# A change to a kernel

A Trainium2 kernel in raw Bass. Each change is traced through the code before it is run; then its result is given, and at the end why.

## The inputs

From the reference program:

~~~python
D_MODEL = 1024
BATCH = 1
SEQ = 256
DEPTH = 1
DEC_BATCH = 8
DEC_SEQ = 4
PAST_LEN = 2048
PAGE_SIZE = 128
D_MIX = D_MODEL
D_RET = D_MIX // 2
D_MOBA = D_MIX - D_RET
RET_HEADS = 4
RET_DK = D_RET // RET_HEADS
RET_DV = D_RET // RET_HEADS
RET_CHUNK = 128
MOBA_HEADS = 8
MOBA_HD = D_MOBA // MOBA_HEADS
MOBA_BLOCK = 256
MOBA_TOPK = 3
MOBA_Q_BLOCK = 64
N_EXPERTS = 32
TOP_K = 4
D_FF = D_MODEL
SWIGLU_LIMIT = 7.0
SWIGLU_ALPHA = 1.702
ROPE_BASE = 10000.0
EPS = 1e-5
D_IN = 4 * D_RET + 3 * D_MOBA
SPLIT_POINTS = (D_RET, 2 * D_RET, 3 * D_RET, 4 * D_RET, 4 * D_RET + D_MOBA, 4 * D_RET + 2 * D_MOBA)
NEG = -1e30
kernel_name = 'hymba_retention_moba_moe_step'
_drawn_inputs = setup_inputs
def setup_inputs(seed: int = 0) -> dict:
    key = jax.random.key(seed)
    ks = jax.random.split(key, 18)
    f32 = jnp.float32
    n_pages = PAST_LEN // PAGE_SIZE
    n_used = DEC_BATCH * n_pages
    n_phys = n_used + n_used // 4
    def nrm(k, shape, s):
        return jax.random.normal(k, shape, f32) * s
    return {
        'x_prompt': nrm(ks[0], (BATCH, SEQ, D_MODEL), 1.0),
        'x_sample': nrm(ks[1], (DEC_BATCH, DEC_SEQ, D_MODEL), 1.0),
        'cache_k': nrm(ks[2], (DEPTH, n_phys, PAGE_SIZE, MOBA_HEADS, MOBA_HD), 1.0),
        'cache_v': nrm(ks[3], (DEPTH, n_phys, PAGE_SIZE, MOBA_HEADS, MOBA_HD), 1.0),
        'state_ret': nrm(ks[4], (DEPTH, DEC_BATCH, RET_HEADS, RET_DK, RET_DV), 0.3),
        'page_table': jax.random.permutation(ks[5], n_phys)[:n_used].reshape(DEC_BATCH, n_pages).astype(jnp.int32),
        'norm1_g': 1.0 + nrm(ks[6], (DEPTH, D_MODEL), 0.02),
        'w_in': nrm(ks[7], (DEPTH, D_MODEL, D_IN), D_MODEL ** -0.5),
        'ret_norm_g': 1.0 + nrm(ks[8], (DEPTH, D_RET), 0.02),
        'w_out': nrm(ks[9], (DEPTH, D_MIX, D_MODEL), D_MIX ** -0.5),
        'norm2_g': 1.0 + nrm(ks[10], (DEPTH, D_MODEL), 0.02),
        'router_w': nrm(ks[11], (DEPTH, D_MODEL, N_EXPERTS), D_MODEL ** -0.5),
        'router_b': nrm(ks[12], (DEPTH, N_EXPERTS), 0.01),
        'w_gate_up': nrm(ks[13], (DEPTH, N_EXPERTS, D_MODEL, 2 * D_FF), D_MODEL ** -0.5),
        'b_gate_up': nrm(ks[14], (DEPTH, N_EXPERTS, 2 * D_FF), 0.01),
        'w_down': nrm(ks[15], (DEPTH, N_EXPERTS, D_FF, D_MODEL), D_FF ** -0.5),
        'b_down': nrm(ks[16], (DEPTH, N_EXPERTS, D_MODEL), 0.01),
        'final_norm_g': 1.0 + nrm(ks[17], (D_MODEL,), 0.02),
    }
def setup_inputs(seed=0):
    import zlib
    import numpy as np
    out = dict(_drawn_inputs(seed))
    spreads = {}
    factors = {'b_gate_up': 8.0, 'b_down': 8.0, 'final_norm_g': 2.853}
    for name, (base, spread) in spreads.items():
        noise = np.random.default_rng([zlib.crc32(name.encode()), seed]).standard_normal(out[name].shape)
        drawn = base * np.exp(spread * noise) if base else spread * noise
        out[name] = __import__('jax').numpy.asarray(drawn.astype(out[name].dtype))
    for name, factor in factors.items():
        out[name] = (out[name] * factor).astype(out[name].dtype)
    return out
~~~

## The kernel

This version passes the check below. Parts that the changes do not touch are left out, as marked.

~~~python
from contextlib import ExitStack
import numpy as np
import concourse.bass as bass
from concourse import mybir
F32 = mybir.dt.float32
I32 = mybir.dt.int32
U32 = mybir.dt.uint32
ALU = mybir.AluOpType
ACT = mybir.ActivationFunctionType
AXX = mybir.AxisListType.X
P = 128
D = 1024
KC = D // P
LP = 256
NS = 32
SEQS = 8
PAGES = 16
TILES = 3
TOK = LP + NS
COLS = (P, P, NS)
E = 32
F2 = 2048
SLOTS = 64
PAIRS = E // 2
ROUNDS = -(-TOK // SLOTS)
EXTRA = 18
RING = 9
WSLOT = 4096
# ... lines 29 to 34 stand in the diff
EPS = 1e-5
RH = 4
MH = 8
SCALE = 64 ** -0.5
# ... lines 39 to 57 left out
    half = 64
# ... lines 59 to 101 left out
    table, at = {"late": (first_late, 0)}, 0
# ... lines 103 to 129 left out
def build_kernel(nc, t, table, outs):
    with ExitStack() as ctx:
        def sem(name):
            return ctx.enter_context(nc.semaphore(name))
# ... lines 134 to 137 left out
        psum = ctx.enter_context(nc.psum_tensor("psum", [P, 8, 512], F32))
        def at(start, *dims):
            flat = arena[:, start:start + int(np.prod(dims))]
            if len(dims) == 1:
                return flat
            names = "abcd"[:len(dims)]
            return flat.rearrange(f"p ({' '.join(names)}) -> p {' '.join(names)}",
                                  **dict(zip(names, dims)))
# ... lines 146 to 161 left out
        def const(name):
            a, n = table[name]
            return consts[:, a:a + n]
        ident = const("ident")
# ... lines 166 to 169 left out
        stat = at(cur, 64); cur += 64
# ... lines 171 to 189 left out
        HT = cur; cur += 2304
# ... lines 191 to 198 left out
        SR = cur; cur += 4096
# ... lines 200 to 204 left out
        MX = cur; cur += 2304
# ... lines 206 to 223 left out
        SLOT_AT = [WSLOT * place for place in PLACE] + [Q]
        assert len(SLOT_AT) == RING and MX == Q + 3328
        gate_slot = [at(a, 2, F2) for a in SLOT_AT]
        down_slot = [at(a, 4, D) for a in SLOT_AT]
# ... lines 228 to 236 left out
        v_blk = at(DN, SEQS, P)
        y = at(SR, TILES, D)
        f_gain = at(SR + 3072, D)
# ... lines 240 to 245 stand in the diff
        xt = at(HT, KC, P)
        g_sb = at(HT + 1024, 512)
        l_sb = at(HT + 1536, 512)
        sg_sb = at(PT, 512)
        a_sb = at(PT + 512, 512)
        at_sb = mv_s.rearrange("p (q t) -> p q t", q=4)
        at_last = at(HT, 4, P)
# ... lines 253 to 258 stand in the diff
        assert 2048 + 2 * TILES * (E + 2) <= 2304
        squares = at(HT, D)
        def token_sum(tile):
            a, b = TAIL_BANKS[tile]
            return psum[:, a:b + 1, :]
        y_out = hn
# ... lines 265 to 280 left out
        before = at(RW + 154, 2, 64)
# ... lines 282 to 290 left out
        iota, earlier = late_const("iota"), late_const("earlier")
# ... lines 292 to 301 left out
        w_dn = t["w_down"][0]
# ... lines 303 to 305 left out
        BLOCKS = [4, 5, 6, 0, 1, 2, 3]
        SLOT = [0, 1, 2, 0, 1, 2, 0]
        late_in, st2_stored = sem("late_in"), sem("st2_stored")
        consts_in, tables_in, gains_in, pages_in, router_in, block0_half = map(sem, (
            "consts_in", "tables_in", "gains_in", "pages_in", "router_in", "block0_half"))
        x_in = [sem(f"x_in{i}") for i in range(TILES)]
        win_in = [sem(f"win_in{i}") for i in range(3)]
        v_in = [sem(f"v_in{i}") for i in range(3)]
        k_in = [sem(f"k_in{i}") for i in range(4)]
        v_rows_ready = sem("v_rows_ready")
        k_rows_ready, k_trans, k_scored = map(sem, ("k_rows_ready", "k_trans", "k_scored"))
        qt_ready, qk_zero, qk_ready, q_own_ready, o_recip = map(sem, (
            "qt_ready", "qk_zero", "qk_ready", "q_own_ready", "o_recip"))
        state_in, y_in, y_s_in, fg_in, bias_in = map(sem, ("state_in", "y_in", "y_s_in", "fg_in", "bias_in"))
        a_full, a_empty, d_full, d_empty = map(sem, ("a_full", "a_empty", "d_full", "d_empty"))
        act_step, dve_step, pool_step = map(sem, ("act_step", "dve_step", "pool_step"))
        zeroed = sem("zeroed")
        x_rms, x_rstd, x_scaled = map(sem, ("x_rms", "x_rstd", "x_scaled"))
        own_full, own_ready = sem("own_full"), sem("own_ready")
        s_evac = sem("s_evac")
        soft_bias, probs_ready, own_probs = map(sem, ("soft_bias", "probs_ready", "own_probs"))
        v_used = sem("v_used")
        o_evac = [sem(f"o_evac{i}") for i in range(2)]
        p_bias, p_exp, p_probs = map(sem, ("p_bias", "p_exp", "p_probs"))
        mvs_ready, mk_stored, mv_stored = map(sem, ("mvs_ready", "mk_stored", "mv_stored"))
        rot_done, kdec_ready, qdec_ready, vblk_ready = map(sem, (
            "rot_done", "kdec_ready", "qdec_ready", "vblk_ready"))
        state_new, state_stored, st2_ready = map(sem, ("state_new", "state_stored", "st2_ready"))
        sig_ready, std_ready, ret_ready = map(sem, ("sig_ready", "std_ready", "ret_ready"))
        wo_full, y_zero, y_ready, y_std, y_rstd, hn_ready = map(sem, (
            "wo_full", "y_zero", "y_ready", "y_std", "y_rstd", "hn_ready"))
        lg_full, d4_ready, e4_ready, gates_ready, rank_full = map(sem, (
            "lg_full", "d4_ready", "e4_ready", "gates_ready", "rank_full"))
        gt_full, rank_ready, moe_zero = map(sem, ("gt_full", "rank_ready", "moe_zero"))
        over_ready, work_ready = sem("over_ready"), sem("work_ready")
        wt_in = [sem(f"wt_in{i}") for i in range(RING)]
        w_used, u_read, esel_ready, hn_copied, quarters_ready = map(sem, (
            "w_used", "u_read", "esel_ready", "hn_copied", "quarters_ready"))
        glu_ready, sigm_ready, a_ready, at_full, at_ready, out_ready = map(sem, (
            "glu_ready", "sigm_ready", "a_ready", "at_full", "at_ready", "out_ready"))
        comb_full, comb_added, sgt_full, sgt_ready = map(sem, (
            "comb_full", "comb_added", "sgt_full", "sgt_ready"))
        lin_ready, selg_eq, qdm_zero = sem("lin_ready"), sem("selg_eq"), sem("qdm_zero")
        sel_ready, selg_ready, xt_full, xt_high, xt_ready = map(sem, (
            "sel_ready", "selg_ready", "xt_full", "xt_high", "xt_ready"))
        picked_ready = sem("picked_ready")
# ... lines 352 to 359 stand in the diff
            for semaphore, value in marks:
                engine.wait_ge(semaphore, value)
        def extra_pairs(engine):
# ... lines 363 to 370 left out
        def _(pe):
            A = Ring((0, 1), a_full, a_empty)
            V = Ring((2, 3), d_full, d_empty)
            mm, tr = nc.tensor.matmul, nc.tensor.transpose
# ... lines 375 to 777 left out
            def count(tile, lhs, src, **flags):
                return mm(psum[:, 6, E * tile:E * (tile + 1)], lhs, picked[:, src, :],
                          skip_group_check=True, **flags)
# ... lines 781 to 794 left out
            def gather(n, kk, first=False):
                pe.wait_ge(sel_ready, n + 1)
                home, at_col = (FIRST_XT, 0) if first and kk else ((6, 7), 2 * P * kk)
                for m in range(2):
# ... lines 799 to 804 left out
                    for bank in range(2):
                        cols = slice(512 * bank + 256 * kk + m, 512 * bank + 256 * (kk + 1), 2)
                        o = psum[:, home[bank], at_col + P * m:at_col + P * (m + 1)]
                        rows = slice(NS * bank, NS * (bank + 1))
                        last = mm(o, hn[rows, 2, cols], sel[rows, 2].rearrange("p a b -> p (a b)"),
                                  start=False, stop=True, skip_group_check=True)
                if kk == 1:
                    last.then_inc(xt_full, 1)
# ... lines 813 to 822 stand in the diff
                    else:
                        for j in range(4):
                            last = mm(psum[NS * j:NS * (j + 1), 3, 0:256], sgt[:, 2 * P:2 * P + NS],
                                      out2[:, 256 * j:256 * (j + 1)], start=True, stop=True)
                    last.then_inc(comb_full, 1)
            def bias(n, e):
                pe.wait_ge(u_read, n * 2 + (e + 1))
                for b, g in ((0, 0), (1, 1), (0, 1), (1, 0)):
                    mm(psum[64 * g:64 * (g + 1), b, :], esel[E * b:E * (b + 1), e, :],
                       bgu[E * b:E * (b + 1), g, :], start=True, stop=False, skip_group_check=True)
            def turn_a(n, e):
                pe.wait_ge(a_ready, n * 2 + (e + 1))
# ... lines 835 to 852 stand in the diff
                              skip_group_check=True)
                for j in range(4):
                    last = mm(psum[NS * j:NS * (j + 1), 0, 0:256], sgt[:, 2 * P:2 * P + NS],
                              out2[:, 256 * j:256 * (j + 1)], start=False, stop=True,
# ... lines 857 to 866 stand in the diff
                pe.wait_ge(esel_ready, n + 1)
                bias(n, 0)
                pe.wait_ge(xt_ready, n + 1)
                for e in range(2):
                    lhs = slice(SLOTS * e, SLOTS * (e + 1))
                    for kk in range(4):
# ... lines 873 to 875 left out
                        pe.wait_ge(wt_in[slot], value)
                        for m in range(2):
                            for b in range(2):
                                for g in range(2):
                                    c = 1024 * g + 512 * b
                                    last = mm(psum[64 * g:64 * (g + 1), b, :], xt[:, 2 * kk + m, lhs],
                                              gate_slot[slot][:, m, c:c + 512], start=False,
                                              stop=kk == 3 and m == 1, skip_group_check=True)
                        last.then_inc(w_used, 1)
# ... lines 885 to 894 stand in the diff
                                      selg[:, tile].rearrange("p a b -> p (a b)"), ident)
                        last.then_inc(sgt_full, 1)
                    else:
                        if ahead:
                            pe.wait_ge(sgt_ready, n + 2)
# ... lines 900 to 903 left out
                        pe.wait_ge(comb_added, n * 5 + 5)
                    pe.wait_ge(at_ready, n * 2 + (e + 1))
                    pe.wait_ge(out_ready, n * 2 + (e + 1))
                    for q in range(2):
                        slot, value = landed(PARTS * e + 4 + q)
                        pe.wait_ge(wt_in[slot], value)
# ... lines 910 to 915 left out
                        last.then_inc(w_used, 1)
            def last_pair(n, landed):
                pe.wait_ge(xt_ready, n + 1)
                pe.wait_ge(esel_ready, n + 1)
                def gates(e):
                    lhs = slice(SLOTS * e, SLOTS * (e + 1))
                    for kk in range(4):
                        slot, value = landed(4 * e + kk)
                        pe.wait_ge(wt_in[slot], value)
                        for m in range(2):
                            for b in range(2):
                                for g in range(2):
                                    c = 1024 * g + 512 * b
                                    last = mm(psum[64 * g:64 * (g + 1), 6 * e + b, :], xt[:, 2 * kk + m, lhs],
                                              gate_slot[slot][:, m, c:c + 512], start=False,
                                              stop=kk == 3 and m == 1, skip_group_check=True)
# ... lines 932 to 944 stand in the diff
                                      a_t[:, m, SLOTS * q:SLOTS * (q + 1)],
                                      down_slot[slot][:, m, 512 * g:512 * (g + 1)],
                                      start=q == 0 and m == 0, stop=q == 1 and m == 3)
                    last.then_inc(w_used, 1)
                bias(n, 0)
# ... lines 950 to 978 stand in the diff
            gather(0, 1, True)
            pe.wait_ge(gates_ready, 1)
            for tile in range(3):
                last = tr(psum[0:E, 2, P * tile:P * (tile + 1)], gates[:, tile, 0:E], ident)
            last.then_inc(gt_full, 1)
            pe.wait_ge(bias_in, 48)
            pe.sem_inc(out_ready, 1)
            pe.sem_inc(sgt_full, 1)
            def in_turn(i, half):
                return lambda part: ((12 * half + part) % RING, i * 64 + 16 * ((12 * half + part) // RING + 1))
            def in_extra(n):
                return lambda part: (part % RING, n * 32 + (16 * (part // RING) - 144)) if part % RING < 3 else \
                    (part, n * 16 + 96)
# ... lines 992 to 1014 stand in the diff
            chain = [0]
            def link(ins):
                chain[0] += 1
                ins.then_inc(act_step, 1)
                act.wait_ge(act_step, chain[0])
            def copy(out, in_, scale=1.0):
                return nc.scalar.activation(out, in_, ACT.Copy, scale=scale)
# ... lines 1022 to 1047 left out
            def square(tile):
                r = COLS[tile]
                act.wait_ge(x_in[tile], 16)
                link(nc.scalar.activation(at(MX, D)[0:r], x_sb[0:r, tile, :], ACT.Square,
                                          accum_out=stat[0:r, tile:tile + 1]))
            def square_root(tiles):
                nc.scalar.activation(stat[:, 3 + tiles.start:3 + tiles.stop], stat[:, tiles], ACT.Sqrt,
                                     scale=1.0 / D, bias=const("eps")).then_inc(x_rms, 1)
# ... lines 1056 to 1075 left out
            def probabilities(g):
                act.wait_ge(soft_bias, g + 1)
                for b in range(8):
                    s = s_raw[:, g, 256 * b:256 * (b + 1)]
                    ins = nc.scalar.activation(s, s, ACT.Exp, bias=sm[:, g, 24 + b:25 + b],
                                               scale=SCALE, accum_out=sm[:, g, 40 + b:41 + b])
                ins.then_inc(probs_ready, 1)
                nc.scalar.activation(own_s[:, g, :], own_s[:, g, :], ACT.Exp,
                                     bias=sm[:, g, 32:33], scale=SCALE,
                                     accum_out=sm[:, g, 48:49]).then_inc(own_probs, 1)
# ... lines 1086 to 1185 left out
            def squares_of(tile):
                r = COLS[tile]
                for h in range(RH):
                    c = 4 * tile + h
                    ins = nc.scalar.activation(squares_ret[0:r, tile, h, :], ret_o[0:r, tile, h, :],
                                               ACT.Square, bias=pm[0:r, 12 + c:13 + c],
                                               accum_out=stat[0:r, 24 + c:25 + c])
# ... lines 1193 to 1201 left out
            nc.scalar.activation(stat[:, 36:48], stat[:, 24:36], ACT.Sqrt, scale=1.0 / P,
                                 bias=const("eps")).then_inc(std_ready, 1)
# ... lines 1204 to 1206 left out
            def root(n, tile):
                act.wait_ge(y_ready, n + 1)
                link(nc.scalar.activation(hn[:, tile, :], y[:, tile, :], ACT.Square,
                                          accum_out=stat[:, 9 + tile:10 + tile]))
                nc.scalar.activation(stat[:, 12 + tile:13 + tile], stat[:, 9 + tile:10 + tile], ACT.Sqrt,
                                     scale=1.0 / D, bias=const("eps")).then_inc(y_std, 1)
# ... lines 1213 to 1230 left out
            copy(lg_t[:, 0:P + NS], psum[:, 4, P:2 * P + NS]).then_inc(lg_copied, 1)
# ... lines 1232 to 1234 left out
            copy(hn[NS:2 * NS, 2, :], hn[0:NS, 2, :]).then_inc(hn_copied, 1)
            act.wait_ge(y_ready, 3)
            link(nc.scalar.activation(hn[:, 1, 0:512], y[:, 1, 0:512], ACT.Square, accum_out=stat[:, 18:19]))
            link(nc.scalar.activation(stat[:, 19:20], stat[:, 18:19], ACT.Identity, scale=1.0 / D,
                                      bias=const("eps")))
            act.wait_ge(y_ready, 4)
            link(nc.scalar.activation(hn[:, 1, 512:D], y[:, 1, 512:D], ACT.Square, accum_out=stat[:, 10:11]))
            nc.scalar.activation(stat[:, 13:14], stat[:, 10:11], ACT.Sqrt, scale=1.0 / D,
                                 bias=stat[:, 19:20]).then_inc(y_std, 1)
# ... lines 1244 to 1246 left out
            def gathered(n, chunks=range(KC)):
                act.wait_ge(xt_full, n + 1)
                for k in chunks:
                    ins = copy(xt[:, k, :], psum[:, 6 + k // 4, P * (k % 4):P * (k % 4 + 1)],
                               scale=gain[:, 20 + 4 * (k % 2) + k // 2:21 + 4 * (k % 2) + k // 2])
                ins.then_inc(xt_ready, 1)
            def pair(n, ahead):
                for e in range(2):
                    act.wait_ge(glu_ready, n * 2 + (e + 1))
                    nc.scalar.activation(sg_sb, g_sb, ACT.Sigmoid, scale=ALPHA).then_inc(sigm_ready, 1)
                    act.wait_ge(at_full, n * 2 + (e + 1))
                    copy(at_sb.rearrange("p q t -> p (q t)"), psum[:, 5, :]).then_inc(at_ready, 1)
                    if e == 0:
                        act.wait_ge(sgt_full, n + 2)
                        copy(sgt, psum[:, 7, 0:TILES * P]).then_inc(sgt_ready, 1)
                    elif ahead:
                        gathered(n + 1)
                    act.wait_ge(w_used, n * 12 + PARTS * (e + 1))
# ... lines 1265 to 1267 left out
                    ins.then_inc(out_ready, 1)
            def last_pair(n):
                for e in range(2):
                    act.wait_ge(glu_ready, n * 2 + (e + 1))
                    nc.scalar.activation(sg_sb, g_sb, ACT.Sigmoid, scale=ALPHA).then_inc(sigm_ready, 1)
                    act.wait_ge(at_full, n * 2 + (e + 1))
# ... lines 1274 to 1286 stand in the diff
                    if k == 2:
                        ins.then_inc(xt_ready, 1)
                        act.wait_ge(xt_full, 1)
                    ins = copy(xt[:, k, :], psum[:, (6, FIRST_XT[0])[k // 2], P * (k % 2):P * (k % 2 + 1)],
                               scale=gain[:, 20 + 4 * (k % 2) + k // 2:21 + 4 * (k % 2) + k // 2])
                ins.then_inc(xt_high, 1)
            gathered_first()
            with act.Fori(0, PAIRS - 1) as n:
# ... lines 1295 to 1319 stand in the diff
            v = nc.vector
            chain = [0]
            def link(ins):
                chain[0] += 1
                ins.then_inc(dve_step, 1)
                dve.wait_ge(dve_step, chain[0])
# ... lines 1326 to 1347 left out
            for s in range(4):
                part = slice(32 * s, 32 * (s + 1))
# ... lines 1350 to 1355 left out
            v.reciprocal(stat[:, 8:9], stat[:, 5:6]).then_inc(x_rstd, 1)
# ... lines 1357 to 1381 left out
            for s in range(4):
                for c in range(4):
                    src = q_t32[32 * c:32 * (c + 1), :].rearrange("p (u w g s i) -> p s g u w i", u=2, w=2, g=2, s=4)
                    ins = v.tensor_copy(qk_heads(c)[32 * s:32 * (s + 1), :, :, :, s:16:4], src[:, s])
            ins.then_inc(qk_ready, 1)
            def choose(g):
# ... lines 1388 to 1390 left out
                gate, peak, bias = w[:, 0:8], w[:, 8:16], w[:, 24:32]
# ... lines 1392 to 1656 left out
            v.tensor_tensor(gates[:, :, 0:E], gates[:, :, 0:E], valid, ALU.mult).then_inc(gates_ready, 1)
# ... lines 1658 to 1660 left out
            dve.sem_inc(u_read, 1)
# ... lines 1662 to 1670 left out
            def pair(n, ahead, gates_of_both_first=False):
                for e in range(2):
                    m = n * 2 + e
                    dve.wait_ge(w_used, n * 12 + ((4 if gates_of_both_first else PARTS) * e + 4))
# ... lines 1675 to 1678 left out
                    v.tensor_scalar(two(l_sb), u[:, :, :, 1], LIMIT, -LIMIT, ALU.min, ALU.max)\
                        .then_inc(u_read, 1)
                    dve.wait_ge(glu_ready, m + 1)
                    dve.wait_ge(u_read, m + 2)
                    v.scalar_tensor_tensor(l_sb, l_sb, 1.0, g_sb, ALU.add, ALU.mult)\
                        .then_inc(lin_ready, 1)
                    dve.wait_ge(lin_ready, m + 1)
# ... lines 1686 to 1707 stand in the diff
                if k == 6:
                    dve.wait_ge(xt_full, 1)
                ins = v.tensor_scalar(xt[:, k, :], psum[:, (7, FIRST_XT[1])[k // 2 - 2], P * (k % 2):P * (k % 2 + 1)],
                                      gain[:, 20 + 4 * (k % 2) + k // 2:21 + 4 * (k % 2) + k // 2], None, ALU.mult)
            ins.then_inc(xt_high, 1)
            dve.wait_ge(gt_full, 1)
            v.tensor_copy(sgt[0:E, :], psum[0:E, 2, 0:TILES * P]).then_inc(sgt_ready, 1)
# ... lines 1715 to 1722 left out
                dve.wait_ge(xt_full, n + 1)
                one_hot(n + 1, slots0, n * 2 + 2, False)
                pair(n, True)
# ... lines 1726 to 1743 stand in the diff
                link(v.tensor_copy(b[:, 1:64], f1[:, 0:63]))
                for d in (1, 2, 4, 8, 16, 32):
                    link(v.tensor_copy(a, b))
# ... lines 1747 to 1763 left out
                with dve.Fori(PAIRS, more + PAIRS) as n:
# ... lines 1765 to 1767 left out
                    slots = iota[:, bass.ds(row, SLOTS)]
                    dve.wait_ge(xt_full, n)
                    one_hot(n, slots, first, False)
                    dve.wait_ge(sgt_full, n + 1)
# ... lines 1772 to 1791 stand in the diff
            chain = [0]
            def link(ins):
                chain[0] += 1
                ins.then_inc(pool_step, 1)
                pool.wait_ge(pool_step, chain[0])
# ... lines 1797 to 1823 left out
            def v_block(h):
                if h:
                    pool.wait_ge(*mark[f"vblk{h - 1}"])
                g_.tensor_tensor(v_blk[0:NS],
                                 z_rv[0:NS, 2, h * P:(h + 1) * P].unsqueeze(1).broadcast_to([NS, SEQS, P]),
                                 const("seq_mask")[0:NS].unsqueeze(2).broadcast_to([NS, SEQS, P]),
                                 ALU.mult).then_inc(vblk_ready, 1)
# ... lines 1831 to 1869 left out
        def _(sp):
# ... lines 1871 to 1906 left out
            def load_part(e, part, slot):
                if part < 4:
                    src = w_gu[e] if isinstance(e, int) else w_gu[bass.ds(e, 1)].rearrange("a d f -> (a d) f")
                    src, dst = src[256 * part:256 * (part + 1), :], gate_slot[slot]
                else:
                    src = w_dn[e] if isinstance(e, int) else w_dn[bass.ds(e, 1)].rearrange("a d f -> (a d) f")
                    src, dst = src[512 * (part - 4):512 * (part - 3), :], down_slot[slot]
# ... lines 1914 to 1946 left out
            sp.dma_start(out2[0:E, :], t["b_down"][0]).then_inc(bias_in, 16)
# ... lines 1948 to 1955 left out
            with sp.Fori(0, TURNS) as i:
                for u in range(TURN):
                    part = RING + u
                    sp.wait_ge(w_used, i * TURN + (u + 1))
                    load_part(i * 6 + part // PARTS, part % PARTS, part % RING)
            for part in range(RING + TURNS * TURN, E * PARTS):
                sp.wait_ge(w_used, part - RING + 1)
# ... lines 1963 to 1972 stand in the diff
            more = extra_pairs(sp)
            with sp.If(more > 0):
                sp.wait_ge(work_ready, 1)
                with sp.Fori(PAIRS, more + PAIRS) as n:
                    e = sp.value_load(work_i[0:1, 0, bass.ds(n - PAIRS, 1)], min_val=0, max_val=E - 2)
                    for part in range(2 * PARTS):
                        sp.wait_ge(w_used, n * 12 + max(0, part - RING + 1))
# ... lines 1980 to 1982 left out
            sp.wait_ge(yo_ready, 1)
            for j in range(4):
                sp.dma_start(outs[1].rearrange("s i d -> (s i) d")[:, 256 * j:256 * (j + 1)],
                             y_out[NS * j:NS * (j + 1), 2, 0:256]).then_inc(stored, 16)
            out_p = outs[0][0].rearrange("(t p) d -> p t d", p=P)
            sp.wait_ge(yo_ready, 2)
            sp.dma_start(out_p[:, 0, :], y_out[:, 0, :]).then_inc(stored, 16)
            for half in range(2):
                sp.wait_ge(yo_ready, 3 + half)
# ... lines 1992 to 2016 left out
~~~

## The check

Each version is built for the chip and then run in the instruction-level simulator with its race detector on. The run must end, and the outputs must be finite and agree with the reference within bounds. A version can fail by a data race, a semaphore race, a deadlock, NaN or inf, wrong values, a read of memory that it has not written, or a refusal by the build. The simulator fills memory that was never written with NaN and refuses most reads of bytes that still belong to an earlier tile.

## Change 1, to the kernel above

~~~diff
--- before.py
+++ after.py
@@ -29,6 +29,8 @@
 PLACE = (7, 0, 6, 4, 5, 3, 1, 2)
 PARTS = 6
 TAIL_BANKS = ((3, 4), (6, 7))
+UNITS = tuple(enumerate((0, 1, 2, 3, 4)))
+LAST_UNITS = tuple(enumerate((0, 1, 4, 3, 2)))
 LAST_PAIR = (0, 1, 2, 3, 6, 7, 8, 9, 4, 5, 10, 11)
 BIG = 1.0e4
 NEG = -1.0e30
@@ -240,6 +242,7 @@
         h2_t = at(HT, KC, TOK)
         hn = at(Z, TILES, D)
         out2 = at(Z + 3072, D)
+        out_e = out2.rearrange("p (e n) -> p e n", e=2)
         y_quarters = at(Z + 4096, 256)
         gain_quarters = at(SR + 2048, 256)
         same_row = at(SR + 2304, P)
@@ -253,6 +256,7 @@
         sel = at(MX + 768, TILES, 2, SLOTS)
         selg = at(MX + 1152, TILES, 2, SLOTS)
         sgt = at(MX + 1536, TILES * P)
+        sides = at(MX + 768, 2, TILES * P)
         esel = at(MX + 1920, 2, SLOTS)
         rankm = at(MX + 2048, TILES, E + 2)
         gates = at(MX + 2048 + TILES * (E + 2), TILES, E + 2)
@@ -352,8 +356,9 @@
         mean_ready = sem("mean_ready")
         rw_ready, lg_part, lg_copied, xt_first = map(sem, ("rw_ready", "lg_part", "lg_copied", "xt_first"))
         sq_ready, f_rstd, yo_ready, stored = map(sem, ("sq_ready", "f_rstd", "yo_ready", "stored"))
-        y_placed, out_half, half_in, final_full, sq_quarters = map(sem, (
-            "y_placed", "out_half", "half_in", "final_full", "sq_quarters"))
+        y_placed, out_half, final_full, sq_quarters, first_out, last_out, sides_ready = map(sem, (
+            "y_placed", "out_half", "final_full", "sq_quarters", "first_out", "last_out", "sides_ready"))
+        piece_in = [sem(f"piece_in{i}") for i in range(3)]
         mark = {}
         block = ctx.enter_context(nc.Block())
         def wait_all(engine, marks):
@@ -813,10 +818,10 @@
                 elif first:
                     last.then_inc(xt_first, 1)
             def combine(m, units):
-                for u in units:
+                for at_place, u in units:
                     tile, half = u // 2, u % 2
-                    if u >= 2:
-                        pe.wait_ge(comb_added, m * 5 + (u - 1))
+                    if at_place >= 2:
+                        pe.wait_ge(comb_added, m * 5 + (at_place - 1))
                     if u < 4:
                         last = mm(psum[:, 3 + half, :], sgt[:, P * tile:P * (tile + 1)],
                                   out2[:, 512 * half:512 * (half + 1)], start=True, stop=True)
@@ -835,18 +840,30 @@
                 for m in range(4):
                     last = tr(psum[:, 5, P * m:P * (m + 1)], a_sb[:, m::4], ident)
                 last.then_inc(at_full, 1)
-            def place_y(m, halves):
+            def place_y(m):
                 pe.wait_ge(sgt_ready, m + 1)
                 pe.wait_ge(comb_added, m * 5)
-                for tile, half in halves:
-                    mm(psum[:, TAIL_BANKS[tile][half], :], ident, y[:, tile, 512 * half:512 * (half + 1)],
-                       start=True, stop=False, skip_group_check=True)
+                for tile in range(2):
+                    for half in range(2):
+                        mm(psum[:, TAIL_BANKS[tile][half], :], ident, y[:, tile, 512 * half:512 * (half + 1)],
+                           start=True, stop=False, skip_group_check=True)
                 mm(psum[:, 0, 0:256], ident, y_quarters, start=True, stop=False, skip_group_check=True)
+            def token_sides(e, tile):
+                for g in range(2):
+                    rows = slice(SLOTS * g, SLOTS * (g + 1))
+                    last = mm(psum[:, TAIL_BANKS[tile][g], :], sides[rows, e, P * tile:P * (tile + 1)],
+                              out_e[rows, e, :], start=False, stop=e == 1, skip_group_check=True)
+                return last
+            def sample_sides(e):
+                for j in range(4):
+                    rows = slice(SLOTS * (j // 2), SLOTS * (j // 2 + 1))
+                    last = mm(psum[NS * j:NS * (j + 1), 0, 0:256], sides[rows, e, 2 * P:2 * P + NS],
+                              out_e[rows, e, 256 * (j % 2):256 * (j % 2 + 1)], start=False, stop=e == 1,
+                              skip_group_check=True)
+                return last
             def combine_last(m):
                 pe.wait_ge(sgt_ready, m + 1)
                 pe.wait_ge(out_ready, m * 2 + 1)
-                pe.wait_ge(out_half, 1)
-                pe.wait_ge(y_placed, 3)
                 def token_tile(tile, half):
                     return mm(psum[:, TAIL_BANKS[tile][half], :], sgt[:, P * tile:P * (tile + 1)],
                               out2[:, 512 * half:512 * (half + 1)], start=False, stop=True,
@@ -857,10 +874,10 @@
                               skip_group_check=True)
                 last.then_inc(final_full, 1)
                 token_tile(0, 0)
+                token_tile(0, 1).then_inc(final_full, 1)
                 pe.wait_ge(sq_quarters, 1)
                 mm(psum[:, 5, 0:1], same_row, stat[:, 52:53],
                    start=True, stop=True).then_inc(final_full, 1)
-                token_tile(0, 1).then_inc(final_full, 1)
                 token_tile(1, 0)
                 token_tile(1, 1).then_inc(final_full, 1)
             def pair(n, landed, ahead):
@@ -885,10 +902,10 @@
                     if e == 0:
                         pe.wait_ge(sgt_ready, n + 1)
                         pe.wait_ge(out_ready, n * 2 + 1)
-                        combine(n, range(2))
+                        combine(n, UNITS[0:2])
                         bias(n, 1)
                         turn_a(n, 0)
-                        combine(n, range(2, 5))
+                        combine(n, UNITS[2:5])
                         pe.wait_ge(selg_ready, n + 1)
                         for tile in range(3):
                             last = tr(psum[:, 7, P * tile:P * (tile + 1)],
@@ -932,13 +949,15 @@
                         last.then_inc(w_used, 1)
                 def down(e, q):
                     slot, value = landed(8 + 2 * e + q)
-                    if e == 1 and q == 1:
-                        pe.wait_ge(half_in, 16)
-                    else:
+                    if e == 0:
                         pe.wait_ge(wt_in[slot], value)
                     a_t = at_last if e else at_sb
                     for m in range(4):
-                        if e == 1 and q == 1 and m == 2:
+                        if e == 1 and m == 0:
+                            pe.wait_ge(piece_in[q], 16)
+                        elif e == 1 and q == 1 and m == 2:
+                            pe.wait_ge(piece_in[2], 16)
+                        elif e == 1 and m == 2 + q:
                             pe.wait_ge(wt_in[slot], value)
                         for g in range(2):
                             last = mm(psum[64 * g:64 * (g + 1), 1 if e else 2, :],
@@ -950,29 +969,46 @@
                 gates(0)
                 pe.wait_ge(sgt_ready, n + 1)
                 pe.wait_ge(out_ready, n * 2 + 1)
-                combine(n, range(2))
+                combine(n, LAST_UNITS[0:2])
                 for b, g in ((0, 0), (1, 1), (0, 1), (1, 0)):
                     mm(psum[64 * g:64 * (g + 1), 6 + b, :], esel[E * b:E * (b + 1), 1, :],
                        bgu[E * b:E * (b + 1), g, :], start=True, stop=False, skip_group_check=True)
                 turn_a(n, 0)
-                combine(n, range(2, 5))
+                combine(n, LAST_UNITS[2:5])
                 pe.wait_ge(selg_ready, n + 1)
-                pe.wait_ge(u_read, n * 2 + 2)
+                pe.wait_ge(at_ready, n * 2 + 1)
                 for tile in range(3):
-                    last = tr(psum[:, 0, P * tile:P * (tile + 1)],
+                    last = tr(psum[:, 5, P * tile:P * (tile + 1)],
                               selg[:, tile].rearrange("p a b -> p (a b)"), ident)
                 last.then_inc(sgt_full, 1)
                 gates(1)
+                down(0, 0)
+                pe.wait_ge(sgt_ready, n + 2)
+                turn_a(n, 1)
                 def finish():
-                    pe.wait_ge(at_ready, n * 2 + 1)
-                    down(0, 0)
-                    turn_a(n, 1)
-                    place_y(n + 1, ((0, 0),))
                     down(0, 1)
                     pe.wait_ge(at_ready, n * 2 + 2)
                     down(1, 0)
                     down(1, 1)
-                return finish
+                def finish_and_combine():
+                    down(0, 1)
+                    pe.wait_ge(at_ready, n * 2 + 2)
+                    pe.wait_ge(sides_ready, 4)
+                    pe.wait_ge(y_placed, 5)
+                    pe.wait_ge(first_out, 1)
+                    sample_sides(0)
+                    token_sides(0, 0)
+                    token_sides(0, 1)
+                    down(1, 0)
+                    down(1, 1)
+                    pe.wait_ge(last_out, 2)
+                    sample_sides(1).then_inc(final_full, 1)
+                    token_sides(1, 0).then_inc(final_full, 1)
+                    pe.wait_ge(sq_quarters, 1)
+                    mm(psum[:, 5, 0:1], same_row, stat[:, 52:53],
+                       start=True, stop=True).then_inc(final_full, 1)
+                    token_sides(1, 1).then_inc(final_full, 1)
+                return finish, finish_and_combine
             pe.wait_ge(hn_ready, 3)
             pe.wait_ge(hn_copied, 1)
             gather(0, 0, True)
@@ -992,23 +1028,22 @@
             with pe.Fori(0, PAIRS // 3) as i:
                 for third in range(3):
                     pair(i * 3 + third, in_turn(i, third), True)
-            finish = last_pair(PAIRS - 1, in_turn(PAIRS // 3, 0))
+            finish, finish_and_combine = last_pair(PAIRS - 1, in_turn(PAIRS // 3, 0))
             more = extra_pairs(pe)
-            with pe.If(more > 0):
+            with pe.If(more < 1):
+                finish_and_combine()
+            with pe.Else():
                 finish()
                 pe.wait_ge(out_half, 1)
                 pe.wait_ge(out_ready, PAIRS * 2 + 1)
-                pe.wait_ge(y_placed, 3)
                 with pe.Fori(PAIRS, more + PAIRS) as n:
                     pe.wait_ge(xt_ready, n)
                     pe.wait_ge(sgt_ready, n + 1)
                     gather(n, 0)
                     gather(n, 1)
                     pair(n, in_extra(n), False)
-                place_y(more + PAIRS, ((0, 0), (0, 1), (1, 0), (1, 1)))
-            with pe.Else():
-                finish()
-            combine_last(more + PAIRS)
+                place_y(more + PAIRS)
+                combine_last(more + PAIRS)
         @block.scalar
         def _(act):
             A = Ring((0, 1), a_full, a_empty)
@@ -1274,13 +1309,11 @@
                     copy((at_last if e else at_sb).rearrange("p q t -> p (q t)"), psum[:, 5, :]).then_inc(at_ready, 1)
                     if e == 0:
                         act.wait_ge(sgt_full, n + 2)
-                        copy(sgt, psum[:, 0, 0:TILES * P]).then_inc(sgt_ready, 1)
-                nc.scalar.activation(stat[:, 63:64], stat[:, 9:10], ACT.Sqrt, scale=1.0 / D, bias=const("eps"))
-                act.wait_ge(w_used, n * 12 + 10)
-                copy(out2[0:64, 0:512], psum[0:64, 2, :])
-                copy(out2[0:64, 512:1024], psum[64:128, 2, :]).then_inc(out_ready, 1)
-                act.wait_ge(w_used, n * 12 + 12)
-                copy(out2[64:128, 0:512], psum[0:64, 1, :]).then_inc(out_ready, 1)
+                        for i in range(2):
+                            for g in range(2):
+                                copy(sides[SLOTS * g:SLOTS * (g + 1), i, :],
+                                     psum[SLOTS * i:SLOTS * (i + 1), 5, 0:TILES * P]).then_inc(sides_ready, 1)
+                        copy(sgt, psum[:, 5, 0:TILES * P]).then_inc(sgt_ready, 1)
             def gathered_first():
                 act.wait_ge(xt_first, 1)
                 for k in range(4):
@@ -1295,25 +1328,41 @@
                 pair(n, True)
             last_pair(PAIRS - 1)
             more = extra_pairs(act)
-            with act.If(more > 0):
+            def root_last(tile, total):
+                nc.scalar.activation(stat[:, 53 + tile:54 + tile], total, ACT.Sqrt,
+                                     scale=1.0 / D, bias=const("eps")).then_inc(sq_ready, 1)
+            def norms():
+                act.wait_ge(final_full, 1)
+                nc.scalar.activation(squares[:, 0:256], psum[:, 0, 0:256], ACT.Square,
+                                     accum_out=stat[:, 52:53]).then_inc(sq_quarters, 1)
+                act.wait_ge(final_full, 3)
+                root_last(2, psum[:, 5, 0:1])
+                for tile in range(2):
+                    if tile:
+                        act.wait_ge(final_full, 4)
+                    link(nc.scalar.activation(squares.rearrange("p (a b) -> p a b", a=2), token_sum(tile), ACT.Square,
+                                              accum_out=stat[:, 50 + tile:51 + tile]))
+                    root_last(tile, stat[:, 50 + tile:51 + tile])
+            done = (PAIRS - 1) * 12
+            linked = chain[0]
+            with act.If(more < 1):
+                nc.scalar.activation(stat[:, 63:64], stat[:, 9:10], ACT.Sqrt, scale=1.0 / D, bias=const("eps"))
+                act.wait_ge(w_used, done + 10)
+                copy(out_e[:, 0, :], psum[:, 2, :]).then_inc(first_out, 1)
+                act.wait_ge(w_used, done + 12)
+                copy(out_e[0:SLOTS, 1, :], psum[0:SLOTS, 1, :]).then_inc(last_out, 1)
+                norms()
+            chain[0] = linked
+            with act.Else():
+                act.wait_ge(w_used, done + 10)
+                copy(out2[0:64, 0:512], psum[0:64, 2, :])
+                copy(out2[0:64, 512:1024], psum[64:128, 2, :]).then_inc(out_ready, 1)
+                act.wait_ge(w_used, done + 12)
+                copy(out2[64:128, 0:512], psum[0:64, 1, :]).then_inc(out_ready, 1)
                 with act.Fori(PAIRS, more + PAIRS) as n:
                     gathered(n)
                     pair(n, False)
-            with act.Else():
-                act.nop()
-            def root_last(tile, total):
-                nc.scalar.activation(stat[:, 53 + tile:54 + tile], total, ACT.Sqrt,
-                                     scale=1.0 / D, bias=const("eps")).then_inc(sq_ready, 1)
-            act.wait_ge(final_full, 1)
-            nc.scalar.activation(squares[:, 0:256], psum[:, 0, 0:256], ACT.Square,
-                                 accum_out=stat[:, 52:53]).then_inc(sq_quarters, 1)
-            act.wait_ge(final_full, 2)
-            root_last(2, psum[:, 5, 0:1])
-            for tile in range(2):
-                act.wait_ge(final_full, 3 + tile)
-                link(nc.scalar.activation(squares.rearrange("p (a b) -> p a b", a=2), token_sum(tile), ACT.Square,
-                                          accum_out=stat[:, 50 + tile:51 + tile]))
-                root_last(tile, stat[:, 50 + tile:51 + tile])
+                norms()
         @block.vector
         def _(dve):
             V = Ring((2, 3), d_full, d_empty)
@@ -1686,22 +1735,24 @@
                     dve.wait_ge(sigm_ready, m + 1)
                     v.tensor_tensor(a_sb, l_sb, sg_sb, ALU.mult).then_inc(a_ready, 1)
                     if e == 0:
-                        added(n)
+                        added(n, LAST_UNITS if gates_of_both_first else UNITS)
                     elif ahead:
                         choose_bias(n * 2 + 2)
-            def added(n):
-                for i in range(5):
+            def added(n, units):
+                for at_place, i in units:
                     tile, half = i // 2, i % 2
-                    dve.wait_ge(comb_full, n * 5 + (i + 1))
+                    dve.wait_ge(comb_full, n * 5 + (at_place + 1))
                     if i < 4:
                         dst, got = y[:, tile, 512 * half:512 * (half + 1)], psum[:, 3 + half, :]
                     else:
                         dst, got = y_quarters, psum[:, 3, 0:256]
                     v.tensor_tensor(dst, got, dst, ALU.add).then_inc(comb_added, 1)
             def place_y():
-                for tile, half in ((0, 1), (1, 0), (1, 1)):
-                    v.tensor_copy(psum[:, TAIL_BANKS[tile][half], :], y[:, tile, 512 * half:512 * (half + 1)])\
-                        .then_inc(y_placed, 1)
+                v.tensor_copy(psum[:, 0, 0:256], y_quarters).then_inc(y_placed, 1)
+                for tile in range(2):
+                    for half in range(2):
+                        v.tensor_copy(psum[:, TAIL_BANKS[tile][half], :], y[:, tile, 512 * half:512 * (half + 1)])\
+                            .then_inc(y_placed, 1)
             choose_bias(0)
             dve.wait_ge(xt_first, 1)
             for k in range(4, KC):
@@ -1726,18 +1777,39 @@
             dve.wait_ge(sgt_full, PAIRS)
             one_hot(PAIRS - 1, slots0, E - 2, True)
             pair(PAIRS - 1, False, True)
-            dve.wait_ge(sgt_ready, PAIRS + 1)
-            dve.wait_ge(comb_added, 5 * PAIRS)
-            place_y()
             v.tensor_copy(same_row.rearrange("p (j i) -> p j i", j=4),
                           const("expert").unsqueeze(1).broadcast_to([P, 4, NS]))
-            dve.wait_ge(w_used, PAIRS * 12)
-            v.tensor_copy(out2[64:128, 512:1024], psum[64:128, 1, :]).then_inc(out_half, 1)
-            dve.wait_ge(fg_in, 16)
-            for j in range(4):
-                v.tensor_copy(gain_quarters[NS * j:NS * (j + 1), :], f_gain[NS * j:NS * (j + 1), 256 * j:256 * (j + 1)])
+            def place_gains():
+                dve.wait_ge(fg_in, 16)
+                for j in range(4):
+                    v.tensor_copy(gain_quarters[NS * j:NS * (j + 1), :],
+                                  f_gain[NS * j:NS * (j + 1), 256 * j:256 * (j + 1)])
+            def final_norm(n, tile, dst, src, gains):
+                dve.wait_ge(sq_ready, n + 1)
+                r = stat[:, 53 + tile:54 + tile]
+                v.reciprocal(r, r).then_inc(f_rstd, 1)
+                dve.wait_ge(f_rstd, n + 1)
+                v.scalar_tensor_tensor(dst, src, r, gains, ALU.mult, ALU.mult).then_inc(yo_ready, 1)
+            halves = lambda a: a.rearrange("p (a b) -> p a b", a=2)
+            def norms():
+                final_norm(0, 2, y_out[:, 2, 0:256], psum[:, 0, 0:256], gain_quarters)
+                final_norm(1, 0, halves(y_out[:, 0, :]), token_sum(0), halves(f_gain))
+                final_norm(2, 1, y_out[:, 1, lo], psum[:, TAIL_BANKS[1][0], :], f_gain[:, lo])
+                v.scalar_tensor_tensor(y_out[:, 1, hi], psum[:, TAIL_BANKS[1][1], :], stat[:, 54:55], f_gain[:, hi],
+                                       ALU.mult, ALU.mult).then_inc(yo_ready, 1)
             more = extra_pairs(dve)
-            with dve.If(more > 0):
+            with dve.If(more < 1):
+                dve.wait_ge(sgt_ready, PAIRS + 1)
+                dve.wait_ge(comb_added, 5 * PAIRS)
+                place_y()
+                dve.wait_ge(w_used, PAIRS * 12)
+                v.tensor_copy(out_e[SLOTS:P, 1, :], psum[SLOTS:P, 1, :]).then_inc(last_out, 1)
+                place_gains()
+                norms()
+            with dve.Else():
+                dve.wait_ge(w_used, PAIRS * 12)
+                v.tensor_copy(out2[64:128, 512:1024], psum[64:128, 1, :]).then_inc(out_half, 1)
+                place_gains()
                 a, b = before[0:1, 0, :], before[0:1, 1, :]
                 f1 = flat[0:1, :]
                 link(v.memset(b, 0.0))
@@ -1772,20 +1844,7 @@
                     one_hot(n, slots, first, True)
                     choose_bias(first)
                     pair(n, False)
-            with dve.Else():
-                dve.nop()
-            def final_norm(n, tile, dst, src, gains):
-                dve.wait_ge(sq_ready, n + 1)
-                r = stat[:, 53 + tile:54 + tile]
-                v.reciprocal(r, r).then_inc(f_rstd, 1)
-                dve.wait_ge(f_rstd, n + 1)
-                v.scalar_tensor_tensor(dst, src, r, gains, ALU.mult, ALU.mult).then_inc(yo_ready, 1)
-            halves = lambda a: a.rearrange("p (a b) -> p a b", a=2)
-            final_norm(0, 2, y_out[:, 2, 0:256], psum[:, 0, 0:256], gain_quarters)
-            final_norm(1, 0, halves(y_out[:, 0, :]), token_sum(0), halves(f_gain))
-            final_norm(2, 1, y_out[:, 1, lo], psum[:, TAIL_BANKS[1][0], :], f_gain[:, lo])
-            v.scalar_tensor_tensor(y_out[:, 1, hi], psum[:, TAIL_BANKS[1][1], :], stat[:, 54:55], f_gain[:, hi],
-                                   ALU.mult, ALU.mult).then_inc(yo_ready, 1)
+                norms()
         @block.gpsimd
         def _(pool):
             g_ = nc.gpsimd
@@ -1963,10 +2022,15 @@
                 in_pair = part - 2 * PARTS * (PAIRS - 1)
                 if in_pair < 0:
                     load_turn(part)
+                elif in_pair == 2 * PARTS - 2:
+                    src = w_dn[E - 1][0:512, :].rearrange("(p m) n -> p m n", p=P)
+                    sp.dma_start(down_slot[part % RING][:, 0:2], src[:, 0:2]).then_inc(piece_in[0], 16)
+                    sp.dma_start(down_slot[part % RING][:, 2:4], src[:, 2:4]).then_inc(wt_in[part % RING], 16)
                 elif in_pair == 2 * PARTS - 1:
                     src = w_dn[E - 1][512:1024, :].rearrange("(p m) n -> p m n", p=P)
-                    sp.dma_start(down_slot[part % RING][:, 0:2], src[:, 0:2]).then_inc(half_in, 16)
-                    sp.dma_start(down_slot[part % RING][:, 2:4], src[:, 2:4]).then_inc(wt_in[part % RING], 16)
+                    sp.dma_start(down_slot[part % RING][:, 0:2], src[:, 0:2]).then_inc(piece_in[1], 16)
+                    sp.dma_start(down_slot[part % RING][:, 2:3], src[:, 2:3]).then_inc(piece_in[2], 16)
+                    sp.dma_start(down_slot[part % RING][:, 3:4], src[:, 3:4]).then_inc(wt_in[part % RING], 16)
                 else:
                     load_part(E - 2 + LAST_PAIR[in_pair] // PARTS, LAST_PAIR[in_pair] % PARTS, part % RING)
             sp.dma_start(f_gain, t["final_norm_g"].partition_broadcast(P)).then_inc(fg_in, 16)
~~~

### Trace

1. Hunks in order.
- Constants: `UNITS`, `LAST_UNITS` pair a place with a unit.
- Views: `out_e` over `out2` ([128, 2, 512]); `sides` at MX+768, 768 columns.
- Semaphores: `half_in` goes; `first_out`, `last_out`, `sides_ready` and three `piece_in` come, net +5.
- PE: `combine` takes places; `place_y(m)` covers all tiles; new `token_sides`, `sample_sides`; `combine_last` loses two waits; `down` waits on pieces; `last_pair` puts selg transposes in bank 5, moves `down(0, 0)` and `turn_a(n, 1)`, and returns two finishers; If/Else swapped.
- ACT: four `sides` copies; final copies and norms move into branches.
- DVE: `added` by units; `place_y` writes banks 0, 3, 4, 6, 7; branches.
- SP: the last two parts arrive in two and three pieces.

2. Which bytes does `sides` take? MX+768 to MX+1536 is exactly `sel` (384 columns) plus `selg` (384); `sgt` starts at MX+1536 and `esel` at MX+1920. `sel` was last read by the gather for pair 15, which precedes `pe.wait_ge(xt_ready, n + 1)` on the queue. `selg` is read by the three transposes that raise `sgt_full`, and ACT copies only after `act.wait_ge(sgt_full, n + 2)`. DVE finished both arrays before `selg_ready`, which PE waits on. The overlay begins after the last reader.

3. Bank 5 now carries three things. `turn_a(n, 0)` fills it; ACT copies it out and raises `at_ready` to 31 (n=15). The printed `pe.wait_ge(at_ready, n * 2 + 1)` is 31, so the selg transposes follow that read. ACT then reads bank 5 five times, the last being `copy(sgt, ...).then_inc(sgt_ready, 1)`. PE waits `sgt_ready, n + 2` = 17 before `turn_a(n, 1)` rewrites the bank. ACT is strict FIFO by the Trainium skill's TensorE page, so the last copy covers the four before it. Overwriting `sgt` is also ordered: all combines stand before the transposes.

4. What did the removed `pe.wait_ge(u_read, n * 2 + 2)` protect? It guarded bank 0, where the transposes used to go over u of expert 0. They no longer go there. Bank 1 is next written by `down(1, 0)`, after `at_ready` 32, which depends on the DVE's second `a_ready` and so on the earlier reads. Bank 2 is written by `down(0, 0)` after `out_ready` 31, the previous pair's reads. Nothing is exposed by the removal.

5. Could the moved instructions deadlock? PE: turn_a(15,0), combines, transposes, gates(1), down(0,0), then `sgt_ready` 17. ACT reaches that copy after `at_full` 31 and `sgt_full` 17, both already issued by PE. DVE's second expert needs `w_used` 180+8, met by gates(1). Then `a_ready` 32, turn_a(15,1), at_last. `at_last` lies over xt columns 0..511, and its copy follows gates(1) through `at_full` 32. Every wait looks backward.

6. Units in the last pair: places 0..4 are units 0, 1, 4, 3, 2 in banks 3, 4, 3, 4, 3. Place 2 waits for one more add (bank 3 drained), place 3 for two (bank 4), place 4 for three (bank 3). DVE runs the same order, because `pair(PAIRS - 1, False, True)` selects `LAST_UNITS`; the other calls use `UNITS` on both sides. `comb_full` and `comb_added` still total 80 after 16 pairs.

7. Do the matmuls with `start=False` add onto DVE-written y? The PSUM page of the Trainium skill says that DVE writes leave the written-bits alone and that a start matmul clears the whole bank in its quadrants. Unit 4 starts with only 256 columns of bank 3, which would leave 256..511 clear; unit 2 then starts over all 512 columns of bank 3 last. Bank 4's last write is unit 3, full width. Banks 6 and 7 end with full-width bias and gates(1); bank 0 with bias(n,0) and gates(0), now untouched by transposes. The bits are set on all partitions and columns needed, so the sums accumulate.

8. Is the DVE `place_y` racing a bank user? It follows `sgt_ready` 17 and `comb_added` 80. Its own reads of banks 3, 4, 6, 7 and 0 precede. PE is then on banks 1, 2 and 5, ACT on 5, 2 and 1. PE's first side matmul waits `y_placed` 5, all five copies. Bank 1 is later read by ACT on partitions 0..63 and DVE on 64..127, different quadrants.

9. Arithmetic of the sides. `sides[64g+s, e]` copies transposed row 64e+s; `out_e[64g+s, e]` is bank 2 or 1 unshifted, half g of expert e. For g=0,1 `token_sides` sums slots into bank `TAIL_BANKS[tile][g]`, the matching column half. `sample_sides` j=0..3 uses rows 64(j//2) and columns 256(j%2), i.e. global 256j. Row tiles 0 and 64 never share a bank × quadrant: tokens use different banks, samples different quadrants. Both operands share start partitions 0 or 64, contraction 64.

10. Buffers for `out_e`: ACT's first copy waits `w_used` 190 (4+4+2 past 180), after all combines that read `out2`. PE waits `first_out`. The second halves use `last_out`, one increment from ACT and one from DVE; the wait for 2 needs both. `sides_ready` 4 is waited before reading sides.

11. Final counts: sample → 1, tile 0 → 2, same_row → 3, tile 1 → 4. ACT waits 1, 3, 4; `combine_last` matches this order. Tile 0 needs no extra wait since 3 implies 2. PE waits `sq_quarters` 1, raised after count 1, so no cycle. Bank 5 column 0 is free after `at_ready` 32. `same_row` is written on DVE before `y_placed` 5 or `out_half`.

12. Is the ACT link count wrong across branches? Two links occur in each `norms()`; `chain[0] = linked` resets it before Else. DVE's fast branch has no link.

13. SP pieces: part 190 is slot 1, value 5·64+32 = 352 = 22·16; one `wt_in` increment per part remains. Part 190: `piece_in[0]` at m=0, `wt_in` at m=2. Part 191: `piece_in[1]` at m=0, `piece_in[2]` at m=2, `wt_in` at m=3. Each covers its columns. Rows 0:512 of expert 31 match `LAST_PAIR[10]` = 10, part 4.

14. Extra branch: `sides` clobbers sel and selg before extra rounds. DVE gets there after `w_used` 192, itself after `sgt_ready` 17, so order holds; whether `one_hot` rewrites every row is in left-out lines. At about 36 tokens per expert against 64 slots this branch is unlikely to run.

15. Forecast: no fault found. The riskiest access is the accumulation on DVE-placed y in bank 3; unit 2 last, with `pe.wait_ge(y_placed, 5)`, closes it. The version should pass.

Verdict before the run: it passes the check (chance of passing: 85 in 100).

### Result

The version passed the check. It also gave the right result on a Trainium2 chip.

## Why change 1 passed

A near version failed with a data race:

~~~text
PsumBankConflict: PSUM bank conflict (core 0): Activation READ(psum) and the earlier DVE READ(psum) both use PSUM bank 1, partitions 0-31, and nothing orders them: the earlier instruction is DVE instruction #526 and engine Activation is only synchronized with DVE instructions through #525.
Prior Instruction I-4164 : DVE TensorCopy wait:S[w_used]>=192 out=[dt.float32@arena_set+41146:[[53184, 128], [1, 256]]] in=[dt.float32@psum_set+768:[[4096, 128], [1, 256]]]  update:S[last_out]++1
[cut]
~~~

From that version to this one (the hunks that bear on the fault; 7 others are left out):

~~~diff
--- before.py
+++ after.py
@@ -1348,6 +1351,7 @@
                 copy(out_e[:, 0, :], psum[:, 2, :]).then_inc(first_out, 1)
                 act.wait_ge(w_used, done + 12)
-                copy(out_e[:, 1, 0:256], psum[:, 1, 0:256]).then_inc(last_out, 1)
+                copy(out_e[0:SLOTS, 1, :], psum[0:SLOTS, 1, :]).then_inc(last_out, 1)
                 norms()
+            chain[0] = linked
             with act.Else():
                 act.wait_ge(w_used, done + 10)
@@ -1800,5 +1804,5 @@
                 place_y()
                 dve.wait_ge(w_used, PAIRS * 12)
-                v.tensor_copy(out_e[:, 1, 256:512], psum[:, 1, 256:512]).then_inc(last_out, 1)
+                v.tensor_copy(out_e[SLOTS:P, 1, :], psum[SLOTS:P, 1, :]).then_inc(last_out, 1)
                 place_gains()
                 norms()
~~~

The easiest place to break is the last evacuation of PSUM bank 1. ACT and DVE both wait for `w_used` 192 (`done + 12` and `PAIRS * 12`) and then read that bank, with nothing ordering one against the other. This version keeps them apart by partition: ACT runs `copy(out_e[0:SLOTS, 1, :], psum[0:SLOTS, 1, :])` on partitions 0-63, and DVE runs `v.tensor_copy(out_e[SLOTS:P, 1, :], psum[SLOTS:P, 1, :])` on 64-127, two whole 32-partition quadrants each.

The near version split the bank by column instead. Its message names DVE's TensorCopy from `psum_set+768` over 128 partitions and 256 elements, with wait `w_used` 192 and update `last_out`. That is `psum[:, 1, 256:512]`. The Activation partner is cut off; likely it is `copy(out_e[:, 1, 0:256], psum[:, 1, 0:256])`.

The deciding rule is on the Trainium skill's PSUM page: two engines must not be in one bank × quadrant at once, two reads and disjoint columns included, while different quadrants of one bank are allowed. The message agrees, naming bank 1, partitions 0-31. The PE's `pe.wait_ge(last_out, 2)` then joins both halves. The near version's result on a chip: not run.

The trace in hindsight. The forecast was right. Step 8 decided it: "ACT on partitions 0..63 and DVE on 64..127, different quadrants", the very split whose lack failed the near version. Step 15 called the accumulation in bank 3 the riskiest access; the runs point at bank 1 instead, though steps 7 and 8 close both. The pass and the chip's right result support the values of steps 7, 9 and 13 on the path that ran. Step 14's extra branch stays open: it rested on left-out lines and on a guess that 36 tokens per expert on average makes the branch unlikely. The near version's message names a copy with update `last_out`, which stands in the fast branch, so that branch ran there; no run shown exercises the extra one. Step 2's gather for pair 15 and step 13's layout of ordinary parts also lean on left-out lines.

To carry over. When two engines share the evacuation of one PSUM bank after the same wait, check that the split is by whole 32-partition quadrants; disjoint columns do not separate them, even for two reads.
